# A change to a kernel

A Trainium2 kernel in Tile for eight cores. Each change is traced through the code before it is run; then its result is given, and at the end why.

## The inputs

From the reference program:

~~~python
D_MODEL = 2048
BATCH = 1
SEQ = 256
DEPTH = 1
CHUNK = 64
D_MIX = D_MODEL
GMLP_HEADS = 8
GMLP_HEAD_DIM = 128
GMLP_WIDTH = GMLP_HEADS * GMLP_HEAD_DIM
GMLP_BLOCK = 128
MLA_HEADS = 8
MLA_NOPE = 128
MLA_ROPE = 64
MLA_QK = MLA_NOPE + MLA_ROPE
MLA_V = 128
MLA_WIDTH = MLA_HEADS * MLA_V
MLA_Q_RANK = 512
MLA_KV_RANK = 256
ROPE_THETA = 10000.0
Q_BLOCK = 128
PEER_HEADS = 8
PEER_N_KEYS = 128
PEER_N_EXPERTS = PEER_N_KEYS * PEER_N_KEYS
PEER_D_KEY = 256
PEER_D_HALF = PEER_D_KEY // 2
PEER_TOPK = 16
PEER_TOKEN_BLOCK = 128
RMS_EPS = 1e-6
IN_COLS = 2 * GMLP_WIDTH + MLA_Q_RANK + MLA_KV_RANK + MLA_ROPE
SPLIT_POINTS = (2 * GMLP_WIDTH, 2 * GMLP_WIDTH + MLA_Q_RANK, 2 * GMLP_WIDTH + MLA_Q_RANK + MLA_KV_RANK)
kernel_name = "hybrid_gmlp_mla_peer_block"
_drawn_inputs = setup_float32
def setup_float32(seed: int = 0) -> dict:
    key = jax.random.key(0)
    ks = jax.random.split(key, 18)
    f32 = jnp.float32
    nrm = lambda k, shape, scale: jax.random.normal(k, shape, f32) * scale
    gain = lambda k, n: 1.0 + 0.05 * jax.random.normal(k, (DEPTH, n), f32)
    return {
        "x": nrm(ks[0], (BATCH, SEQ, D_MODEL), 1.0),
        "norm_mix_g": gain(ks[1], D_MODEL),
        "w_in": nrm(ks[2], (DEPTH, D_MODEL, IN_COLS), D_MODEL ** -0.5),
        "gmlp_vnorm_g": gain(ks[3], GMLP_WIDTH),
        "gmlp_ws": nrm(ks[4], (DEPTH, GMLP_HEADS, GMLP_BLOCK, GMLP_BLOCK), GMLP_BLOCK ** -0.5),
        "gmlp_bs": 1.0 + nrm(ks[5], (DEPTH, GMLP_HEADS, GMLP_BLOCK), 0.1),
        "mla_qnorm_g": gain(ks[6], MLA_Q_RANK),
        "mla_w_uq": nrm(ks[7], (DEPTH, MLA_Q_RANK, MLA_HEADS * MLA_QK), MLA_Q_RANK ** -0.5),
        "mla_kvnorm_g": gain(ks[8], MLA_KV_RANK),
        "mla_w_ukv": nrm(ks[9], (DEPTH, MLA_KV_RANK, MLA_HEADS * (MLA_NOPE + MLA_V)), MLA_KV_RANK ** -0.5),
        "mla_qk_q_g": gain(ks[10], MLA_QK),
        "mla_qk_k_g": gain(ks[11], MLA_QK),
        "w_out": nrm(ks[12], (DEPTH, D_MIX, D_MODEL), D_MIX ** -0.5),
        "norm_ffn_g": gain(ks[13], D_MODEL),
        "peer_w_q": nrm(ks[14], (DEPTH, D_MODEL, PEER_HEADS * PEER_D_KEY), D_MODEL ** -0.5),
        "peer_subkeys": nrm(ks[15], (DEPTH, PEER_HEADS, 2, PEER_N_KEYS, PEER_D_HALF), PEER_D_HALF ** -0.5),
        "peer_u": nrm(ks[16], (DEPTH, PEER_N_EXPERTS, D_MODEL), D_MODEL ** -0.5),
        "peer_v": nrm(ks[17], (DEPTH, PEER_N_EXPERTS, D_MODEL), PEER_HEADS ** -0.5),
    }
def setup_float32(seed=0):
    import zlib
    import numpy as np
    out = dict(_drawn_inputs(seed))
    spreads = {}
    factors = {'mla_qnorm_g': 4.453,
     'mla_kvnorm_g': 4.081,
     'mla_qk_q_g': 4.693,
     'mla_qk_k_g': 4.761,
     'gmlp_vnorm_g': 8.0,
     'gmlp_bs': 3.117,
     'norm_ffn_g': 3.927}
    for name, (base, spread) in spreads.items():
        noise = np.random.default_rng([zlib.crc32(name.encode()), seed]).standard_normal(out[name].shape)
        drawn = base * np.exp(spread * noise) if base else spread * noise
        out[name] = __import__('jax').numpy.asarray(drawn.astype(out[name].dtype))
    for name, factor in factors.items():
        out[name] = (out[name] * factor).astype(out[name].dtype)
    return out
def setup_inputs():
    return {k: jnp.asarray(v).astype(jnp.bfloat16) for k, v in setup_float32(0).items()}
~~~

## The kernel

This version passes the check below. Parts that the changes do not touch are left out, as marked.

~~~python
import numpy as np
import ml_dtypes
import concourse.bass as bass
from concourse import mybir
AL = mybir.AluOpType
AF = mybir.ActivationFunctionType
AX = mybir.AxisListType
BF = mybir.dt.bfloat16
F32 = mybir.dt.float32
U32 = mybir.dt.uint32
C8 = ("core_a", "core_b", "hbm")
EPS = 1e-6
# ... lines 13 to 33 left out
    for tt in range(2):
# ... lines 35 to 44 left out
def kernel(tc, ins, outs):
    nc = tc.nc
    out = outs[0]
    mm = nc.tensor.matmul
    tr = nc.tensor.transpose
    V, S, G, Q = nc.vector, nc.scalar, nc.gpsimd, nc.sync
    ET = mybir.EngineType
    import contextlib
    with contextlib.ExitStack() as es:
        P = es.enter_context(tc.sbuf_pool(name="sb", bufs=1))
        PT = es.enter_context(tc.psum_pool(name="pt", bufs=2))
        PP = es.enter_context(tc.psum_pool(name="pp", bufs=4))
        es.enter_context(nc.allow_non_contiguous_dma("small gains"))
        VR = es.enter_context(tc.sbuf_pool(name="vr", bufs=1))
        UR = es.enter_context(tc.sbuf_pool(name="ur", bufs=1))
        top = [36 * 1024, 28 * 1024, 20 * 1024, 0]
        def sb(shape, dt, name, **k):
            return P.tile(shape, dt, name=name, **k)
        def va(shape, dt, name, off=None):
            n = int(np.prod(shape[1:])) * (4 if dt in (F32, U32) else 2)
            n = (n + 31) // 32 * 32
            if off is None:
                z = int(name in ("pr", "prb", "x2T", "sq", "PTs", "qkT")) or 2 * int(name in ("qkR", "krr", "t1", "t2", "qkb")) or 3 * int(name in ("ctb", "stb", "u1", "uT", "krs", "t3", "t4", "bsB", "vm", "gB"))
                off = top[z]
                top[z] += n
                assert top[0] <= 56 * 1024 and top[1] <= 36 * 1024 and top[2] <= 28 * 1024 and top[3] <= 8192, (name, top)
            return VR.tile(shape, dt, name=name, offset=off)
        def ur(shape, dt, name, slot):
            return UR.tile(shape, dt, name=name, offset=slot * 4096)
        def pt():
            return PT.tile([128, 1024], BF, name="ptt", tag="ptt")
        def pp():
            return PP.tile([128, 512], F32, name="ppt", tag="ppt")
        def pu():
            return PT.tile([128, 512], F32, name="put", tag="put")
        def after(inst, prev):
            tc.add_manual_dep(
                inst.ins, prev.ins.name,
                mybir.DependencyInfo(mybir.DependencyClass.Sync, mybir.DependencyReason.DATA), reason="load order",
            )
        identF = sb([128, 128], F32, "identF")
        G.memset(identF[:], 0.0)
        G.affine_select(
            out=identF[:], in_=identF[:], pattern=[[-1, 128]], compare_op=AL.not_equal, fill=1.0, base=0, channel_multiplier=1
# ... lines 89 to 94 stand in the diff
        G.memset(mhalf[:], -0.5)
        onesF = sb([128, 128], F32, "onesF")
        G.memset(onesF[:], 1.0)
        ones = sb([128, 128], BF, "ones")
        G.memset(ones[:], 1.0)
        zrow = va([1, 128], BF, "zrow")
        krow = va([1, 2, 256], BF, "krow")
        io16 = sb([128, 16, 16], BF, "io16")
        ioC = sb([128, 128, 16], BF, "ioC")
        def rpow(dst, src, n):
            G.tensor_tensor(out=dst, in0=src, in1=mhalf[0 : src.shape[0], 0:n], op=AL.pow)
        T = [sb([128, 8, 256], BF, f"T{i}") for i in range(4)]
        stC = sb([8, 256], F32, "stC")
        stV = sb([8, 256], F32, "stV")
        x2A = [sb([128, 8, 256], BF, f"x2A{m}") for m in range(2)]
        st2A = sb([8, 256], F32, "st2A")
        R4 = [sb([128, 48], BF, f"R4_{i}") for i in range(2)]
        cAll, mixA, mixB = T[0], T[1], T[2]
        Gr = [T[0], T[1]]
        RS = [T[2], T[3]]
        shared = [*T, stC, stV, *x2A, st2A, *R4]
        cc = es.enter_context(
            tc.collective(replica_groups=[list(range(8))], shared_outs=[t[:] for t in shared], sems=16)
        )
        sems = list(cc.sems)
        es.enter_context(tc.manual_schedule(engines={ET.PE, ET.Activation, ET.DVE, ET.SP}))
        def bcast(dst, src, **pat):
            s = sems.pop(0)
            inc = cc.remote_dma_broadcast_einops(dst, src, remote_sem=s, **pat)
            cc.wait_inc(s, inc, acquire=[dst])
        x_sb = va([128, 2, 2048], BF, "x_sb", 0)
        xin = ins["x"]
        for tt in range(2):
            Q.dma_start(out=x_sb[:, tt, :], in_=xin[0, tt * 128 : tt * 128 + 128, :])
        gmix = va([128, 16], BF, "gmix")
        S.dma_start(out=gmix[:], in_=ins["norm_mix_g"][0, :].rearrange("(p k) -> p k", k=16))
        S.dma_start(out=grow[0:4, :], in_=ins["mla_qnorm_g"][0, :].rearrange("(k p) -> k p", p=128))
        S.dma_start(out=grow[4:6, :], in_=ins["mla_kvnorm_g"][0, :].rearrange("(k p) -> k p", p=128))
        S.dma_start(out=grow[6:8, 0:64], in_=ins["mla_kvnorm_g"][0, 192:256].partition_broadcast(2))
        pid = Q.partition_id()
        win = va([128, 16, 384], BF, "win", 8192)
        w_in = ins["w_in"]
        def wcols(off):
            return w_in[0, :, bass.ds(off, 128)].rearrange("(p k) c -> p k c", k=16)
        c6 = (pid + 2) >> 3
        c7 = (pid + 1) >> 3
        wc = wcols(nc.s_assert_within(2048 + pid * 128 - c6 * 64 - c7 * 128, 2048, 2752))
# ... lines 142 to 147 stand in the diff
        cst = va([128, 260], F32, "cst")
        ctab = nc.inline_tensor(_consts(), name="ctab")
        Q.dma_start(out=cst[:], in_=ctab[:])
        brow = va([1, 2, 128], BF, "brow")
        Q.dma_start(out=brow[:, 0, :], in_=ins["gmlp_vnorm_g"][0:1, :])
        Q.dma_start(out=brow[:, 1, :], in_=ins["gmlp_bs"][0, 0:1, :])
# ... lines 154 to 159 stand in the diff
        Q.dma_start(out=wuq[:], in_=ins["mla_w_uq"][0, :, :].rearrange("(k p) c -> p k c", p=128))
        wukv = va([128, 2, 256], BF, "wukv")
        Q.dma_start(out=wukv[:], in_=ins["mla_w_ukv"][0, :, :].rearrange("(k p) c -> p k c", p=128))
        gate1 = []
        gate1.append(Q.dma_start(out=win[:, :, 0:128], in_=wcols(pid * 128)))
        gffn = sb([128, 2], BF, "gffn")
        gate1.append(Q.dma_start(out=gffn[:], in_=ins["norm_ffn_g"][0, :].rearrange("(p m) -> p m", m=2)))
        sk = va([128, 2, 128], BF, "sk")
        gate1.append(Q.dma_start(out=sk[:], in_=ins["peer_subkeys"][0, 0, :, :, :].rearrange("h n d -> n h d")))
        wout = va([128, 16, 256], BF, "wout", 57344)
        woutr = ins["w_out"][0, :, :].rearrange("(k p) c -> p k c", p=128)
        gate1.append(Q.dma_start(out=wout[:, 0:8, :], in_=woutr[:, 0:8, :]))
        xc = va([128, 2, 256], BF, "xc")
        gate1.append(Q.dma_start(out=xc[:], in_=xin[0, :, bass.ds(pid * 256, 256)].rearrange("(a p) c -> p a c", p=128)))
        gate1.append(Q.dma_start(out=wout[:, 8:16, :], in_=woutr[:, 8:16, :]))
        G.memset(zrow[:], 0.0)
        G.memset(zrow[:, 0:64], 1.0)
        G.memset(krow[:], 0.0)
        G.memset(krow[:, 0, 64:256], -1e30)
        G.memset(krow[:, 1, 192:256], -1e30)
        G.iota(io16[:], [[0, 16], [1, 16]], base=0, channel_multiplier=0, allow_small_or_imprecise_dtypes=True)
        G.iota(ioC[:], [[1, 128], [0, 16]], base=0, channel_multiplier=0, allow_small_or_imprecise_dtypes=True)
        UT = [None] * 16
        ust = [None] * 16
        Vt = [None] * 16
        wq = sb([128, 8, 2, 256], BF, "wq")
        def load_u(i):
            ust[i] = P.tile([128, 2048], BF, name="ust", tag="ust", bufs=2)
            return Q.dma_start(out=ust[i][:], in_=ins["peer_u"][0, i * 128 : i * 128 + 128, :])
        def trans_u(i, engines):
            UT[i] = ur([128, 16, 128], BF, f"UT{i}", i)
            for h in range(2):
                p = pt()
                for kk in range(8):
                    k = h * 8 + kk
                    R, m = k // 2, k % 2
                    tr(p[:, kk * 128 : kk * 128 + 128], ust[i][:, R * 256 + m : R * 256 + 256 : 2], ident[:])
                dst, src = UT[i][:, h * 8 : h * 8 + 8, :], p[:].rearrange("p (a b) -> p a b", a=8)
                if engines[h] == "v":
                    V.tensor_copy(dst, src)
                else:
                    S.copy(dst, src)
        def load_wq():
            return Q.dma_start(out=wq[:], in_=ins["peer_w_q"][0, :, :].rearrange("(r p m) c -> p r m c", p=128, m=2))
        def load_v(i):
            Vt[i] = VR.tile([128, 2048], BF, name=f"V{i}", offset=i * 4096)
# ... lines 206 to 214 stand in the diff
            S.activation(junk[:], x_sb[:, tt, :], AF.Square, scale=2048 ** -0.5, accum_out=ssx[:, tt : tt + 1])
        gmixf = va([128, 16], F32, "gmixf")
        V.tensor_copy(gmixf[:], gmix[:])
        gm1 = va([128, 16], F32, "gm1")
        V.tensor_scalar(out=gm1[:], in0=gmix[:], scalar1=-1.0, scalar2=None, op0=AL.add)
        xT = va([128, 16, 256], BF, "xT", 20480)
        for tt in range(2):
            for h in range(2):
                p = pt()
# ... lines 224 to 235 stand in the diff
        pc = pp()
        for k in range(16):
            mm(pc[:, 0:256], lhsT=win[:, k, 256:384], rhs=xT[:, k, :], start=k == 0, stop=False)
        rxp = pp()
        mm(rxp[:, 256:257], lhsT=grow[:], rhs=oh8[:], start=True, stop=True)
        for k in range(16):
            mm(pc[:, 0:256], lhsT=wd[:, k, :], rhs=xT[:, k, :], start=False, stop=k == 15)
        mm(rxp[:, 0:256], lhsT=onesF[:], rhs=dgx[:], start=True, stop=True)
        rxB = va([128, 256], F32, "rxB")
        gcol = va([128, 8], F32, "gcol")
        V.tensor_copy(rxB[:], rxp[:, 0:256])
        V.tensor_copy(gcol[:, 0:1], rxp[:, 256:257])
        c1 = va([128, 256], F32, "c1")
        V.tensor_tensor(out=c1[:], in0=pc[:, 0:256], in1=rxB[:], op=AL.mult)
        cT = va([128, 256], BF, "cT")
        g1 = V.tensor_scalar(out=cT[:], in0=c1[:], scalar1=gcol[:, 0:1], scalar2=None, op0=AL.mult)
# ... lines 252 to 401 stand in the diff
            msv = va([128, 2], F32, "msv")
# ... lines 403 to 408 stand in the diff
                mm(pr3[:, tt * 128 : tt * 128 + 128], lhsT=vs[:, tt, :], rhs=wsT[:], start=True, stop=True)
            av = va([128, 2, 128], F32, "av")
            V.scalar_tensor_tensor(
# ... lines 412 to 417 stand in the diff
        PTs = va([128, 3, 128], BF, "PTs")
        smx = va([128, 2], F32, "smx")
        ssm = va([128, 2], F32, "ssm")
        pr = va([128, 2, 256], F32, "pr")
        prb = va([128, 2, 256], BF, "prb")
        pS = [pp(), pp()]
        for tt in range(2):
            n = 128 * (tt + 1)
            q0 = tt * 128
            mm(pS[tt][:, 0:n], lhsT=zrow[:], rhs=krow[:, tt, 0:n], start=True, stop=False)
            mm(pS[tt][:, 0:n], lhsT=qkR[:, 0, q0 : q0 + 128], rhs=qkR[:, 1, 0:n], start=False, stop=False)
            mm(pS[tt][:, 0:n], lhsT=qkT[:, 0, q0 : q0 + 128], rhs=qkT[:, 1, 0:n], start=False, stop=True)
# ... lines 430 to 438 stand in the diff
            n = 128 * (tt + 1)
# ... lines 440 to 445 stand in the diff
            V.tensor_copy(PTs[:, tt : tt + tt + 1, :], pPT[:, tt * 128 : tt * 128 + n].rearrange("p (a b) -> p a b", b=128))
            for b in range(tt + 1):
                mm(pb2[:, q0 : q0 + 128], lhsT=vm[:, b, :], rhs=PTs[:, tt + b, :], start=b == 0, stop=b == tt)
# ... lines 449 to 457 stand in the diff
            for R in range(8):
# ... lines 459 to 470 stand in the diff
        S.activation(sq[:], x2T[:], AF.Square)
        pst = pp()
        for m in range(2):
            mm(pst[0:1, 0:256], lhsT=ones[:, 0:1], rhs=sq[:, m, :], start=m == 0, stop=m == 1)
        s2f = sb([1, 256], F32, "s2f")
        V.tensor_copy(s2f[:], pst[0:1, 0:256])
        bcast(st2A[:], s2f[:], repeat="R p t -> S (R p) t")
        p = pt()
        for h in range(2):
            tr(p[:, h * 128 : h * 128 + 128], sk[:, h, :], ident[:])
        skT = sb([128, 2, 128], BF, "skT")
        V.tensor_copy(skT[:], p[:, 0:256].rearrange("p (a b) -> p a b", a=2))
        trans_u(2, "vs")
        trans_u(3, "vs")
        x2r = sb([128, 2, 256], F32, "x2r")
        for tt in range(2):
            pr2 = pp()
            for m in range(2):
                tr(pr2[:, m * 128 : m * 128 + 128], x2T[:, m, tt * 128 : tt * 128 + 128], identF[:])
            V.tensor_copy(x2r[:, tt, :].rearrange("p (a b) -> p b a", b=2), pr2[:, 0:256].rearrange("p (b a) -> p b a", b=2))
        r2 = sb([128, 2], F32, "r2")
        r2s = sb([128, 2], F32, "r2s")
        dg = sb([128, 256], F32, "dg")
        rB = sb([128, 256], F32, "rB")
        def norm2():
            r2p = pp()
            for tt in range(2):
                mm(r2p[:, 256 + tt : 257 + tt], lhsT=st2A[:, tt * 128 : tt * 128 + 128], rhs=s2k[:], start=True, stop=True)
            V.tensor_scalar(out=r2s[:], in0=r2p[:, 256:258], scalar1=EPS, scalar2=None, op0=AL.add)
            rpow(r2[:], r2s[:], 2)
            for tt in range(2):
                V.tensor_scalar(out=dg[:, tt * 128 : tt * 128 + 128], in0=identF[:], scalar1=r2[:, tt : tt + 1], scalar2=None, op0=AL.mult)
            mm(r2p[:, 0:256], lhsT=onesF[:], rhs=dg[:], start=True, stop=True)
            V.tensor_copy(rB[:], r2p[:, 0:256])
        s2k = sb([8, 1], F32, "s2k")
        V.tensor_copy(s2k[:], cst[0:8, 259:260])
        A = sb([128, 16, 256], BF, "A")
        pas = {}
        def u_mm(i2):
            pa = pas[i2] = pu()
            for j in range(2):
                i = i2 * 2 + j
                for m in range(2):
                    for R in range(8):
                        mm(pa[:, j * 256 : j * 256 + 256], lhsT=UT[i][:, R * 2 + m, :], rhs=x2A[m][:, R, :], start=m + R == 0, stop=m + R == 8)
        def u_act(i2):
            at = P.tile([128, 2, 256], F32, name="at", tag="at", bufs=2)
            V.tensor_tensor(out=at[:], in0=pas[i2][:].rearrange("p (a b) -> p a b", a=2), in1=rB[:].unsqueeze(1).to_broadcast([128, 2, 256]), op=AL.mult)
            S.activation(A[:, i2 * 2 : i2 * 2 + 2, :], at[:], AF.Gelu_apprx_tanh)
# ... lines 520 to 537 left out
        def queries():
            pq2 = [pp(), pp()]
            for m in range(2):
                for h in range(2):
                    for R in range(8):
                        mm(pq2[h][:, 0:256], lhsT=wq[:, R, m, h * 128 : h * 128 + 128], rhs=x2A[m][:, R, :], start=m + R == 0, stop=m + R == 8)
            S.copy(qs[:, 0, :], pq2[0][:, 0:256])
            V.tensor_copy(qs[:, 1, :], pq2[1][:, 0:256])
        def scores(tt):
            pss[tt] = pp()
            for h in range(2):
                mm(pss[tt][:, h * 128 : h * 128 + 128], lhsT=qs[:, h, tt * 128 : tt * 128 + 128], rhs=skT[:, h, :], start=True, stop=True)
# ... lines 550 to 557 left out
        def topk_b(tt):
            V.tensor_copy(mif[:, tt, :, :], mi[:, tt, :, :])
            V.tensor_tensor(
                out=cand[:], in0=mv[:, tt, 0, :].unsqueeze(2).to_broadcast([128, 16, 16]),
                in1=mv[:, tt, 1, :].unsqueeze(1).to_broadcast([128, 16, 16]), op=AL.add,
# ... lines 563 to 570 left out
            V.tensor_scalar(out=nb[:, tt : tt + 1], in0=tv[:, tt, 0:1], scalar1=r2[:, tt : tt + 1], scalar2=-1.0, op0=AL.mult, op1=AL.mult)
            S.activation(ge[:, tt, :], tv[:, tt, :], AF.Exp, bias=nb[:, tt : tt + 1], scale=r2[:, tt : tt + 1], accum_out=gz[:, tt : tt + 1])
# ... lines 573 to 575 left out
            for h in range(2):
                V.tensor_tensor(out=ohs[:], in0=io16[:], in1=tijb[:, tt, h, :].unsqueeze(2).to_broadcast([128, 16, 16]), op=AL.is_equal)
                V.tensor_tensor(out=ohs[:], in0=ohs[:], in1=mif[:, tt, h, :].unsqueeze(1).to_broadcast([128, 16, 16]), op=AL.mult)
                V.tensor_reduce(out=e32[:, tt, h, :], in_=ohs[:], axis=AX.X, op=AL.add)
            V.tensor_copy(pk[:, tt, 0:2, :], e32[:, tt, :, :])
            V.reciprocal(gz[:, tt : tt + 1], gz[:, tt : tt + 1])
            V.tensor_scalar(out=pk[:, tt, 2, :], in0=ge[:, tt, :], scalar1=gz[:, tt : tt + 1], scalar2=None, op0=AL.mult)
        def send_pk(tt):
            pk_ps = pt()
            for a in range(3):
                tr(pk_ps[0:16, a * 128 : a * 128 + 128], pk[:, tt, a, :], ident[:])
            pkT = sb([16, 8, 3, 16], BF, f"pkT{tt}")
            V.tensor_copy(
                pkT[:].rearrange("p s a t -> p a s t"),
                pk_ps[0:16, 0:384].rearrange("p (a s t) -> p a s t", a=3, s=8),
            )
            bcast(R4[tt][:], pkT[:].rearrange("p s a t -> p s (a t)"), rearrange="R k S f -> S (R k) f")
        oh2, oh1, Gs = [None, None], [None, None], [None, None]
        def onehots(tt):
            oh2[tt] = ur([128, 128, 16], BF, f"oh2_{tt}", 4 + 2 * tt)
            oh1[tt] = ur([128, 128, 16], BF, f"oh1_{tt}", 5 + 2 * tt)
            bc = lambda o: R4[tt][:, o : o + 16].unsqueeze(1).to_broadcast([128, 128, 16])
            V.tensor_tensor(out=oh2[tt][:], in0=ioC[:], in1=bc(16), op=AL.is_equal)
            V.tensor_tensor(out=oh1[tt][:], in0=ioC[:], in1=bc(0), op=AL.is_equal)
            V.tensor_tensor(out=oh1[tt][:], in0=oh1[tt][:], in1=bc(32), op=AL.mult)
        def gates(tt):
            Gs[tt] = ur([128, 8, 16, 16], BF, f"Gs_{tt}", tt)
            for b in range(4):
                pg = pp()
                for t in range(4):
                    tk = b * 4 + t
                    mm(pg[:, t * 128 : t * 128 + 128], lhsT=oh2[tt][:, :, tk], rhs=oh1[tt][:, :, tk], start=True, stop=True)
                dst = Gs[tt][:, :, :, b * 4 : b * 4 + 4].rearrange("p c i t -> p (c i) t")
                src = pg[:].rearrange("p (t e) -> p e t", t=4)
                if b % 2:
                    V.tensor_copy(dst, src)
# ... lines 612 to 631 stand in the diff
        u_act(0)
        scores(0)
        scores(1)
        topk_a(0)
        trans_u(4, "ss")
        u_mm(1)
        trans_u(5, "ss")
        topk_b(0)
        u_act(1)
        trans_u(6, "ss")
        u_mm(2)
        send_pk(0)
        topk_a(1)
        trans_u(7, "ss")
        u_act(2)
        trans_u(8, "ss")
        u_mm(3)
        topk_b(1)
        trans_u(9, "ss")
        u_act(3)
        trans_u(10, "ss")
        u_mm(4)
        send_pk(1)
        trans_u(11, "vs")
        u_act(4)
        onehots(0)
        trans_u(12, "vs")
        u_mm(5)
        gates(0)
        u_act(5)
        trans_u(13, "vs")
        trans_u(14, "vs")
        u_mm(6)
        onehots(1)
# ... lines 666 to 675 stand in the diff
            for j in range(4):
                po = pp()
                for i in range(16):
                    mm(po[:], lhsT=H[tt][:, i, :], rhs=Vt[i][:, j * 512 : j * 512 + 512], start=i == 0, stop=i == 15)
                (V.tensor_copy if j % 2 else S.copy)(part[:, j * 512 : j * 512 + 512], po[:])
            bcast(RS[tt][:], part[:].rearrange("p (s f) -> p s f", s=8), rearrange="R p S f -> S p R f")
        for tt in range(2):
            pf = pu()
            for R in range(8):
                mm(pf[:, 0:256], lhsT=ident[:], rhs=RS[tt][:, R, :], start=R == 0, stop=R == 7)
            fin = sb([128, 256], BF, f"fin{tt}")
            V.tensor_tensor(out=fin[:], in0=pf[:, 0:256], in1=x2r[:, tt, :], op=AL.add)
            bcast(x2A[tt][:], fin[:], repeat="R p t -> S p R t")
            Q.dma_start(out=out[0, tt * 128 : tt * 128 + 128, :].rearrange("p (r c) -> p r c", r=8), in_=x2A[tt][:])
~~~

## The check

Each version is built for the chip and then run in the instruction-level simulator with its race detector on. The run must end, and the outputs must be finite and agree with the reference within bounds. A version can fail by a data race, a semaphore race, a deadlock, NaN or inf, wrong values, a read of memory that it has not written, or a refusal by the build. The simulator fills memory that was never written with NaN and refuses most reads of bytes that still belong to an earlier tile. Tile gives a tile its slot at its first write; tiles of one tag take their slots in the order in which the code first writes them, while other ready work may be reordered; a deadlock over slots is found when the kernel is built. The race detector takes semaphore waits and drains, with what follows from them, as order. Queue order serves between TensorE's matmuls and transposes, except in the row-tile case below; on another engine it does not order a compute instruction's write after an earlier compute instruction's read, whatever the distance. It also counts as data races, when nothing orders them, two engines on one PSUM bank and 32-partition quadrant, reads included; two matmuls from different row tiles of one tiling mode into one bank and quadrant; and two Pool instructions in which different Q7 cores both read or both write the same 16 partitions, the cores being counted from each operand's start partition. A wait on an engine's compute instruction covers its earlier compute instructions. Most reads of SBUF or PSUM bytes last written under another tensor's name are refused, padding included.

## Change 1, to the kernel above

~~~diff
--- before.py
+++ after.py
@@ -89,6 +89,8 @@
         )
         ident = sb([128, 128], BF, "ident")
         G.tensor_copy(ident[:], identF[:])
+        wz = va([128, 512], BF, "wz", 61440 - 4096)
+        V.memset(wz[:], 0.0)
         grow = va([8, 128], BF, "grow")
         G.memset(grow[:], 1.0)
         mhalf = sb([128, 16], F32, "mhalf")
@@ -142,6 +144,7 @@
         Q.dma_start(out=win[:, 0:8, 256:384], in_=wc[:, 0:8, :])
         Q.dma_start(out=win[:, 8:16, 256:384], in_=wc[:, 8:16, :])
         oh8 = va([8, 1], BF, "oh8")
+        own = sb([128, 8], BF, "own")
         eye8 = nc.inline_tensor(np.eye(8, dtype=_bf16), name="eye8")
         Q.dma_start(out=oh8[:], in_=eye8[:, bass.ds(pid, 1)])
         Q.dma_start(out=win[:, :, 128:256], in_=wcols(1024 + pid * 128))
@@ -154,6 +157,7 @@
         grw = va([1, 2, 192], BF, "grw")
         Q.dma_start(out=grw[:, 0, :], in_=ins["mla_qk_q_g"][0:1, :])
         Q.dma_start(out=grw[:, 1, :], in_=ins["mla_qk_k_g"][0:1, :])
+        Q.dma_start(out=own[:], in_=eye8[bass.ds(pid, 1), :].partition_broadcast(128) if False else eye8[bass.ds(pid, 1), :].to_broadcast([128, 8]))
         ws_sb = va([128, 128], BF, "ws_sb")
         Q.dma_start(out=ws_sb[:], in_=ins["gmlp_ws"][0, 0, :, :])
         wuq = va([128, 4, 192], BF, "wuq")
@@ -206,9 +210,11 @@
             return Q.dma_start(out=Vt[i][:], in_=ins["peer_v"][0, i * 128 : i * 128 + 128, :])
         for i in range(4):
             load_u(i)
-        load_wq()
-        for i in range(4, 16):
-            load_u(i)
+        wrm = pp()
+        def warm(n):
+            for _ in range(n):
+                mm(wrm[:, 0:512], lhsT=wz[:, 0:128], rhs=wz[:], start=True, stop=True)
+        warm(8)
         ssx = va([128, 2], F32, "ssx")
         junk = va([128, 2048], BF, "junk", 28672)
         for tt in range(2):
@@ -224,12 +230,12 @@
                 for kk in range(8):
                     tr(p[:, kk * 128 : kk * 128 + 128], x_sb[:, tt, h * 8 + kk : 2048 : 16], ident[:])
                 V.tensor_copy(xT[:, h * 8 : h * 8 + 8, tt * 128 : tt * 128 + 128], p[:].rearrange("p (a b) -> p a b", a=8))
+        rx = va([128, 2], F32, "rx")
+        V.tensor_scalar(out=ssx[:], in0=ssx[:], scalar1=EPS, scalar2=None, op0=AL.add)
+        rpow(rx[:], ssx[:], 2)
         wd = va([128, 16, 128], BF, "wd", 32768)
         for k in range(16):
             V.tensor_scalar(out=wd[:, k, :], in0=win[:, k, 256:384], scalar1=gm1[:, k : k + 1], scalar2=None, op0=AL.mult)
-        rx = va([128, 2], F32, "rx")
-        V.tensor_scalar(out=ssx[:], in0=ssx[:], scalar1=EPS, scalar2=None, op0=AL.add)
-        rpow(rx[:], ssx[:], 2)
         dgx = va([128, 256], F32, "dgx")
         for tt in range(2):
             V.tensor_scalar(out=dgx[:, tt * 128 : tt * 128 + 128], in0=identF[:], scalar1=rx[:, tt : tt + 1], scalar2=None, op0=AL.mult)
@@ -252,150 +258,154 @@
         for d in gate1:
             after(d, g1)
         bcast(cAll[:], cT[:], repeat="R p t -> S p R t")
-        sqc = va([128, 256], BF, "sqc")
-        S.activation(sqc[:], c1[:], AF.Square)
-        psc = pp()
-        mm(psc[0:1, 0:256], lhsT=ones[:, 0:1], rhs=sqc[:], start=True, stop=True)
-        sc1 = va([1, 256], F32, "sc1")
-        S.copy(sc1[:], psc[0:1, 0:256])
-        bcast(stC[:], sc1[:], repeat="R p t -> S (R p) t")
+        xg = ur([128, 16, 256], BF, "xg", 14)
         for k in range(16):
-            V.tensor_scalar(out=win[:, k, 128:256], in0=win[:, k, 128:256], scalar1=gmixf[:, k : k + 1], scalar2=None, op0=AL.mult)
+            if k % 2:
+                S.activation(xg[:, k, :], xT[:, k, :], AF.Copy, scale=gmixf[:, k : k + 1])
+            else:
+                V.tensor_scalar(out=xg[:, k, :], in0=xT[:, k, :], scalar1=gmixf[:, k : k + 1], scalar2=None, op0=AL.mult)
+            if k == 3:
+                sqc = va([128, 256], BF, "sqc")
+                S.activation(sqc[:], c1[:], AF.Square)
+                psc = pp()
+                mm(psc[0:1, 0:256], lhsT=ones[:, 0:1], rhs=sqc[:], start=True, stop=True)
+                sc1 = va([1, 256], F32, "sc1")
+                S.copy(sc1[:], psc[0:1, 0:256])
+                bcast(stC[:], sc1[:], repeat="R p t -> S (R p) t")
         pv = pp()
         for tt in range(2):
             for k in range(16):
-                mm(pv[:, tt * 128 : tt * 128 + 128], lhsT=xT[:, k, tt * 128 : tt * 128 + 128], rhs=win[:, k, 128:256], start=k == 0, stop=k == 15)
+                mm(pv[:, tt * 128 : tt * 128 + 128], lhsT=xg[:, k, tt * 128 : tt * 128 + 128], rhs=win[:, k, 128:256], start=k == 0, stop=k == 15)
         v_sb = va([128, 2, 128], BF, "v_sb")
         st = va([128, 2], F32, "st")
         jk = va([128, 2, 128], BF, "jk")
         for tt in range(2):
             S.activation(v_sb[:, tt, :], pv[:, tt * 128 : tt * 128 + 128], AF.Gelu_apprx_tanh, scale=rx[:, tt : tt + 1])
-        for tt in range(2):
-            V.scalar_tensor_tensor(
-                out=jk[:, tt, :], in0=v_sb[:, tt, :], scalar=1.0, in1=v_sb[:, tt, :], op0=AL.mult, op1=AL.mult,
-                accum_out=st[:, tt : tt + 1],
-            )
-        psv = pp()
-        for tt in range(2):
-            mm(psv[0:1, tt * 128 : tt * 128 + 128], lhsT=st[:, tt : tt + 1], rhs=identF[:], start=True, stop=True)
-        sv1 = va([1, 256], F32, "sv1")
-        V.tensor_copy(sv1[:], psv[0:1, 0:256])
-        bcast(stV[:], sv1[:], repeat="R p t -> S (R p) t")
         G.affine_select(
             out=ws_sb[:], in_=ws_sb[:], pattern=[[-1, 128]], compare_op=AL.is_ge, fill=0.0, base=0, channel_multiplier=1
         )
         p = pt()
         tr(p[:, 0:128], ws_sb[:], ident[:])
         wsT = va([128, 128], BF, "wsT")
-        V.tensor_copy(wsT[:], p[:, 0:128])
+        S.copy(wsT[:], p[:, 0:128])
         pb = pp()
         mm(pb[:, 0:128], lhsT=ones[0:1, :], rhs=brow[:, 1, :], start=True, stop=True)
         mm(pb[:, 128:256].rearrange("p (a b) -> p a b", a=2), lhsT=ones[0:1, :], rhs=grw[:, :, 128:192], start=True, stop=True)
         mm(pb[:, 256:257], lhsT=brow[:, 0, :], rhs=ones[0:1, 0:1], start=True, stop=True)
         for w in range(2):
             mm(pb[:, 257 + w : 258 + w], lhsT=grw[:, w, 0:128], rhs=ones[0:1, 0:1], start=True, stop=True)
-        V.tensor_copy(gcol[:, 1:4], pb[:, 256:259])
+        S.copy(gcol[:, 1:4], pb[:, 256:259])
         bsB = va([128, 128], F32, "bsB")
-        V.tensor_copy(bsB[:], pb[:, 0:128])
+        S.copy(bsB[:], pb[:, 0:128])
         gB = va([128, 2, 64], F32, "gB")
-        V.tensor_scalar(out=gB[:, 0, :], in0=pb[:, 128:192], scalar1=192 ** -0.5, scalar2=None, op0=AL.mult)
-        V.tensor_copy(gB[:, 1, :], pb[:, 192:256])
+        S.activation(gB[:, 0, :], pb[:, 128:192], AF.Copy, scale=192 ** -0.5)
+        S.copy(gB[:, 1, :], pb[:, 192:256])
         gqc = va([128, 1], F32, "gqc")
         V.scalar_tensor_tensor(out=gqc[:], in0=gcol[:, 2:3], scalar=192 ** -0.5, in1=gcol[:, 3:4], op0=AL.mult, op1=AL.mult)
         cosb = cst[:, 0:128].rearrange("p (a b) -> p a b", a=2)
         sinb = cst[:, 128:256].rearrange("p (a h b) -> p a h b", a=2, h=2)
         ctb = va([128, 2, 2, 64], F32, "ctb")
         stb = va([128, 2, 2, 2, 32], F32, "stb")
-        for w in range(2):
-            V.tensor_tensor(out=ctb[:, w, :, :], in0=cosb, in1=gB[:, w, :].unsqueeze(1).to_broadcast([128, 2, 64]), op=AL.mult)
+        for w in (1, 0):
+            G.tensor_tensor(out=ctb[:, w, :, :], in0=cosb, in1=gB[:, w, :].unsqueeze(1).to_broadcast([128, 2, 64]), op=AL.mult)
             for h in range(2):
-                V.tensor_tensor(
+                G.tensor_tensor(
                     out=stb[:, w, :, h, :], in0=sinb[:, :, h, :],
                     in1=gB[:, w, 32 - 32 * h : 64 - 32 * h].unsqueeze(1).to_broadcast([128, 2, 32]), op=AL.mult,
                 )
+        for tt in range(2):
+            V.scalar_tensor_tensor(
+                out=jk[:, tt, :], in0=v_sb[:, tt, :], scalar=1.0, in1=v_sb[:, tt, :], op0=AL.mult, op1=AL.mult,
+                accum_out=st[:, tt : tt + 1],
+            )
+        psv = pp()
+        for tt in range(2):
+            mm(psv[0:1, tt * 128 : tt * 128 + 128], lhsT=st[:, tt : tt + 1], rhs=identF[:], start=True, stop=True)
+        sv1 = va([1, 256], F32, "sv1")
+        S.copy(sv1[:], psv[0:1, 0:256])
+        bcast(stV[:], sv1[:], repeat="R p t -> S (R p) t")
         def rope(dst, src, w, t1, t2):
             for h in range(2):
                 V.tensor_tensor(out=t2[:, :, h * 32 : h * 32 + 32], in0=src[:, :, 32 - 32 * h : 64 - 32 * h], in1=stb[:, w, :, h, :], op=AL.mult)
             V.tensor_tensor(out=t1[:], in0=src, in1=ctb[:, w, :, :], op=AL.mult)
             V.tensor_tensor(out=dst, in0=t1[:], in1=t2[:], op=AL.add)
-        for k in range(16):
-            V.tensor_scalar(out=win[:, k, 0:128], in0=win[:, k, 0:128], scalar1=gmixf[:, k : k + 1], scalar2=None, op0=AL.mult)
-        pu_ = pp()
-        for k in range(16):
-            mm(pu_[:, 0:256], lhsT=win[:, k, 0:128], rhs=xT[:, k, :], start=k == 0, stop=k == 15)
-        u1 = va([128, 256], F32, "u1")
-        V.tensor_tensor(out=u1[:], in0=pu_[:, 0:256], in1=rxB[:], op=AL.mult)
-        uT = va([128, 256], BF, "uT")
-        S.activation(uT[:], u1[:], AF.Gelu_apprx_tanh)
         pq = pp()
         pkv = pp()
         pms = pp()
         for tt in range(2):
+            mm(pms[:, 128 + tt * 4 : 130 + tt * 4], lhsT=stC[:, tt * 128 : tt * 128 + 128], rhs=cst[0:8, 256:258], start=True, stop=True)
+        for tt in range(2):
             mm(pms[:, tt * 64 : tt * 64 + 64], lhsT=cAll[64:128, 6, tt * 128 : tt * 128 + 128], rhs=ident[64:128, 64:128], start=True, stop=True)
-        for tt in range(2):
-            mm(pms[:, 128 + tt * 4 : 130 + tt * 4], lhsT=stC[:, tt * 128 : tt * 128 + 128], rhs=cst[0:8, 256:258], start=True, stop=True)
         for tt in range(2):
             for k in range(2):
                 mm(pkv[:, tt * 256 : tt * 256 + 256], lhsT=cAll[:, 4 + k, tt * 128 : tt * 128 + 128], rhs=wukv[:, k, :], start=k == 0, stop=k == 1)
         for tt in range(2):
             for k in range(4):
                 mm(pq[:, tt * 192 : tt * 192 + 192], lhsT=cAll[:, k, tt * 128 : tt * 128 + 128], rhs=wuq[:, k, :], start=k == 0, stop=k == 3)
-        r3 = va([128, 2, 2], F32, "r3")
-        ms3 = va([128, 2, 2], F32, "ms3")
-        V.tensor_scalar(out=ms3[:], in0=pms[:, 128:136].rearrange("p (a b) -> p a b", a=2)[:, :, 0:2], scalar1=EPS, scalar2=None, op0=AL.add)
-        rpow(r3[:].rearrange("p a b -> p (a b)"), ms3[:].rearrange("p a b -> p (a b)"), 4)
-        kr = pms[:, 0:128].rearrange("p (a b) -> p a b", a=2)
+        M3 = va([128, 2, 2], F32, "M3")
+        V.tensor_scalar(out=M3[:], in0=pms[:, 128:136].rearrange("p (a b) -> p a b", a=2)[:, :, 0:2], scalar1=EPS, scalar2=None, op0=AL.add)
+        rkv = va([128, 2], F32, "rkv")
+        rpow(rkv[:], M3[:, :, 1], 2)
         krs = va([128, 2, 64], F32, "krs")
-        V.tensor_copy(krs[:], kr)
+        V.tensor_copy(krs[:], pms[:, 0:128].rearrange("p (a b) -> p a b", a=2))
         krr = va([128, 2, 64], F32, "krr")
         t1 = va([128, 2, 64], F32, "t1")
         t2 = va([128, 2, 64], F32, "t2")
-        sq3 = va([128, 2, 3], F32, "sq3")
+        ss = va([128, 3, 2], F32, "ss")
         jq = va([128, 192], BF, "jq")
         jq2 = va([128, 128], BF, "jq2")
         vm = va([128, 2, 128], BF, "vm")
         qkb = va([128, 2, 2, 192], BF, "qkb")
+        Mi = va([128, 2], F32, "Mi")
+        V.reciprocal(Mi[:], M3[:, :, 1])
+        for tt in range(2):
+            S.activation(jq2[:], pkv[:, tt * 256 : tt * 256 + 128], AF.Square, accum_out=ss[:, 1, tt : tt + 1])
         for tt in range(2):
             V.scalar_tensor_tensor(
                 out=jk[:, 0, 0:64], in0=krs[:, tt, :], scalar=1.0, in1=krs[:, tt, :], op0=AL.mult, op1=AL.mult,
-                accum_out=sq3[:, tt, 2:3],
+                accum_out=ss[:, 2, tt : tt + 1],
             )
-        for tt in range(2):
-            S.activation(jq2[:], pkv[:, tt * 256 : tt * 256 + 128], AF.Square, scale=r3[:, tt, 1:2], accum_out=sq3[:, tt, 1:2])
         pq3 = pq[:, 0:384].rearrange("p (a b) -> p a b", a=2)
-        for tt in range(2):
-            S.activation(jq[:], pq[:, tt * 192 : tt * 192 + 192], AF.Square, scale=r3[:, tt, 0:1], accum_out=sq3[:, tt, 0:1])
+        V.tensor_tensor(out=ss[:, 1, :], in0=ss[:, 1, :], in1=Mi[:], op=AL.mult)
+        V.tensor_tensor(out=ss[:, 1, :], in0=ss[:, 1, :], in1=ss[:, 2, :], op=AL.add)
+        V.tensor_scalar(out=ss[:, 1, :], in0=ss[:, 1, :], scalar1=1.0 / 192, scalar2=EPS, op0=AL.mult, op1=AL.add)
+        ak = va([128, 2], F32, "ak")
+        rpow(ak[:], ss[:, 1, :], 2)
+        for tt in range(2):
+            S.activation(jq[:], pq[:, tt * 192 : tt * 192 + 192], AF.Square, accum_out=ss[:, 0, tt : tt + 1])
         rope(krr[:], krs[:], 1, t1, t2)
         V.tensor_copy(qkb[:, :, 0, 0:128], pq3[:, :, 0:128])
-        aqk = va([128, 2, 2], F32, "aqk")
-        V.tensor_tensor(out=sq3[:, :, 1:2], in0=sq3[:, :, 1:2], in1=sq3[:, :, 2:3], op=AL.add)
-        V.tensor_scalar(out=sq3[:, :, 0:2], in0=sq3[:, :, 0:2], scalar1=1.0 / 192, scalar2=EPS, op0=AL.mult, op1=AL.add)
-        G.tensor_tensor(out=aqk[:], in0=sq3[:, :, 0:2], in1=mhalf[:, 0:4].rearrange("p (a b) -> p a b", a=2), op=AL.pow)
         t3 = va([128, 2, 64], F32, "t3")
         t4 = va([128, 2, 64], F32, "t4")
+        a2k = va([128, 2], F32, "a2k")
+        V.tensor_tensor(out=a2k[:], in0=ak[:], in1=rkv[:], op=AL.mult)
+        for tt in range(2):
+            S.activation(qkb[:, tt, 1, 0:128], pkv[:, tt * 256 : tt * 256 + 128], AF.Copy, scale=a2k[:, tt : tt + 1])
+            V.tensor_scalar(out=qkb[:, tt, 1, 128:192], in0=krr[:, tt, :], scalar1=ak[:, tt : tt + 1], scalar2=None, op0=AL.mult)
+        V.tensor_scalar(out=ss[:, 2, :], in0=M3[:, :, 0], scalar1=EPS, scalar2=None, op0=AL.mult)
+        V.scalar_tensor_tensor(out=ss[:, 0, :], in0=ss[:, 0, :], scalar=1.0 / 192, in1=ss[:, 2, :], op0=AL.mult, op1=AL.add)
+        a2q = va([128, 2], F32, "a2q")
+        rpow(a2q[:], ss[:, 0, :], 2)
         rope(qkb[:, :, 0, 128:192], pq3[:, :, 128:192], 0, t3, t4)
         pT = pt()
         for tt in range(2):
-            tr(pT[:, tt * 128 : tt * 128 + 128], qkb[:, tt, 0, 0:128], ident[:])
-            tr(pT[0:64, 256 + tt * 128 : 384 + tt * 128], qkb[:, tt, 0, 128:192], ident[:])
+            tr(pT[:, tt * 128 : tt * 128 + 128], qkb[:, tt, 1, 0:128], ident[:])
+        for tt in range(2):
+            tr(pT[0:64, 256 + tt * 128 : 384 + tt * 128], qkb[:, tt, 1, 128:192], ident[:])
         qkT = va([128, 2, 256], BF, "qkT")
-        V.tensor_scalar(out=qkT[:, 0, :], in0=pT[:, 0:256], scalar1=gqc[:], scalar2=None, op0=AL.mult)
         qkR = va([64, 2, 256], BF, "qkR")
-        V.tensor_copy(qkR[:, 0, :], pT[0:64, 256:512])
-        for tt in range(2):
-            S.activation(vm[:, tt, :], pkv[:, tt * 256 + 128 : tt * 256 + 256], AF.Copy, scale=r3[:, tt, 1:2])
-        a2 = va([128, 2, 2], F32, "a2")
-        V.tensor_tensor(out=a2[:], in0=aqk[:], in1=r3[:], op=AL.mult)
-        for tt in range(2):
-            S.activation(qkb[:, tt, 1, 0:128], pkv[:, tt * 256 : tt * 256 + 128], AF.Copy, scale=a2[:, tt, 1:2])
-            V.tensor_scalar(out=qkb[:, tt, 1, 128:192], in0=krr[:, tt, :], scalar1=aqk[:, tt, 1:2], scalar2=None, op0=AL.mult)
-        pT = pt()
-        for tt in range(2):
-            tr(pT[0:64, 256 + tt * 128 : 384 + tt * 128], qkb[:, tt, 1, 128:192], ident[:])
-            tr(pT[:, tt * 128 : tt * 128 + 128], qkb[:, tt, 1, 0:128], ident[:])
         S.copy(qkT[:, 1, :], pT[:, 0:256])
+        pT2 = pt()
+        for tt in range(2):
+            tr(pT2[:, tt * 128 : tt * 128 + 128], qkb[:, tt, 0, 0:128], ident[:])
+        for tt in range(2):
+            tr(pT2[0:64, 256 + tt * 128 : 384 + tt * 128], qkb[:, tt, 0, 128:192], ident[:])
+        V.tensor_scalar(out=qkT[:, 0, :], in0=pT2[:, 0:256], scalar1=gqc[:], scalar2=None, op0=AL.mult)
         V.tensor_copy(qkR[:, 1, :], pT[0:64, 256:512])
-        def gmlp():
+        V.tensor_copy(qkR[:, 0, :], pT2[0:64, 256:512])
+        for tt in range(2):
+            S.activation(vm[:, tt, :], pkv[:, tt * 256 + 128 : tt * 256 + 256], AF.Copy, scale=rkv[:, tt : tt + 1])
+        def gmlp_a():
             pr3 = pp()
             for tt in range(2):
                 mm(pr3[:, 256 + tt : 257 + tt], lhsT=stV[:, tt * 128 : tt * 128 + 128], rhs=cst[0:8, 258:259], start=True, stop=True)
@@ -403,6 +413,8 @@
             V.tensor_scalar(out=msv[:], in0=pr3[:, 256:258], scalar1=EPS, scalar2=None, op0=AL.add)
             rv = va([128, 2], F32, "rv")
             rpow(rv[:], msv[:], 2)
+            return pr3, rv
+        def gmlp_b(pr3, rv):
             vs = va([128, 2, 128], BF, "vs")
             for tt in range(2):
                 V.tensor_scalar(out=vs[:, tt, :], in0=v_sb[:, tt, :], scalar1=rv[:, tt : tt + 1], scalar2=None, op0=AL.mult)
@@ -412,6 +424,15 @@
                 out=av[:], in0=pr3[:, 0:256].rearrange("p (a b) -> p a b", a=2), scalar=gcol[:, 1:2],
                 in1=bsB[:].unsqueeze(1).to_broadcast([128, 2, 128]), op0=AL.mult, op1=AL.add,
             )
+            pu_ = pp()
+            for k in range(16):
+                mm(pu_[:, 0:256], lhsT=win[:, k, 0:128], rhs=xg[:, k, :], start=k == 0, stop=k == 15)
+            u1 = va([128, 256], F32, "u1")
+            V.tensor_tensor(out=u1[:], in0=pu_[:, 0:256], in1=rxB[:], op=AL.mult)
+            uT = va([128, 256], BF, "uT")
+            S.activation(uT[:], u1[:], AF.Gelu_apprx_tanh)
+            return av, uT
+        def gmlp_c(av, uT):
             aT = va([128, 256], BF, "aT")
             V.tensor_tensor(out=aT[:], in0=av[:].rearrange("p a b -> p (a b)"), in1=uT[:], op=AL.mult)
             bcast(mixA[:], aT[:], repeat="R p t -> S p R t")
@@ -430,9 +451,9 @@
         for tt in range(2):
             n = 128 * (tt + 1)
             V.tensor_reduce(out=smx[:, tt : tt + 1], in_=pS[tt][:, 0:n], axis=AX.X, op=AL.max, negate=True)
-            V.tensor_tensor(out=smx[:, tt : tt + 1], in0=smx[:, tt : tt + 1], in1=a2[:, tt, 0:1], op=AL.mult)
-            S.activation(pr[:, tt, 0:n], pS[tt][:, 0:n], AF.Exp, bias=smx[:, tt : tt + 1], scale=a2[:, tt, 0:1], accum_out=ssm[:, tt : tt + 1])
-        gmlp()
+            V.tensor_tensor(out=smx[:, tt : tt + 1], in0=smx[:, tt : tt + 1], in1=a2q[:, tt : tt + 1], op=AL.mult)
+            S.activation(pr[:, tt, 0:n], pS[tt][:, 0:n], AF.Exp, bias=smx[:, tt : tt + 1], scale=a2q[:, tt : tt + 1], accum_out=ssm[:, tt : tt + 1])
+        ga = gmlp_a()
         pPT = pt()
         pb2 = pp()
         for tt in range(2):
@@ -440,6 +461,10 @@
             q0 = tt * 128
             V.reciprocal(ssm[:, tt : tt + 1], ssm[:, tt : tt + 1])
             V.tensor_scalar(out=prb[:, tt, 0:n], in0=pr[:, tt, 0:n], scalar1=ssm[:, tt : tt + 1], scalar2=None, op0=AL.mult)
+        gb = gmlp_b(*ga)
+        for tt in range(2):
+            n = 128 * (tt + 1)
+            q0 = tt * 128
             for b in range(tt + 1):
                 s = tt + b
                 tr(pPT[:, s * 128 : s * 128 + 128], prb[:, tt, b * 128 : b * 128 + 128], ident[:])
@@ -449,9 +474,12 @@
         bT = va([128, 256], BF, "bT")
         V.tensor_copy(bT[:], pb2[:, 0:256])
         bcast(mixB[:], bT[:], repeat="R p t -> S p R t")
+        gmlp_c(*gb)
         gffnf = sb([128, 2], F32, "gffnf")
         V.tensor_copy(gffnf[:], gffn[:])
         px = [pu(), pu()]
+        trans_u(0, "sv")
+        trans_u(1, "sv")
         x2T = va([128, 2, 256], F32, "x2T")
         x2g = sb([128, 2, 256], BF, "x2g")
         for m in range(2):
@@ -459,12 +487,10 @@
                 mm(px[m][:, 0:256], lhsT=wout[:, R, m::2], rhs=mixA[:, R, :], start=R == 0, stop=False)
             for tt in range(2):
                 mm(px[m][:, tt * 128 : tt * 128 + 128], lhsT=xc[:, tt, m::2], rhs=ident[:], start=False, stop=False)
-        trans_u(0, "ss")
-        trans_u(1, "ss")
         for m in range(2):
             for R in range(8):
                 mm(px[m][:, 0:256], lhsT=wout[:, 8 + R, m::2], rhs=mixB[:, R, :], start=False, stop=R == 7)
-            V.tensor_scalar(out=x2g[:, m, :], in0=px[m][:, 0:256], scalar1=gffnf[:, m : m + 1], scalar2=None, op0=AL.mult)
+            g2 = V.tensor_scalar(out=x2g[:, m, :], in0=px[m][:, 0:256], scalar1=gffnf[:, m : m + 1], scalar2=None, op0=AL.mult)
             bcast(x2A[m][:], x2g[:, m, :], repeat="R p t -> S p R t")
             S.copy(x2T[:, m, :], px[m][:, 0:256])
         sq = va([128, 2, 256], BF, "sq")
@@ -612,20 +638,27 @@
                 else:
                     S.copy(dst, src)
             bcast(Gr[tt][:], Gs[tt][:].rearrange("p c i t -> p c (i t)"), rearrange="R p S f -> S p R f")
-        H = [None, None]
-        def hmul(tt):
-            H[tt] = ur([128, 16, 128], BF, f"H{tt}", 2 + tt)
-            Grv = Gr[tt][:].rearrange("p r (i t) -> p r i t", i=16)
-            for R in range(8):
-                V.tensor_tensor(
-                    out=H[tt][:, :, R * 16 : R * 16 + 16], in0=A[:, :, tt * 128 + R * 16 : tt * 128 + R * 16 + 16],
-                    in1=Grv[:, R, :, :], op=AL.mult,
-                )
+        H = [ur([128, 16, 128], BF, f"H{tt}", 2 + tt) for tt in range(2)]
+        def hmul(tt, a, b):
+            V.tensor_tensor(
+                out=H[tt][:, a:b, :].rearrange("p i (r t) -> p i r t", r=8),
+                in0=A[:, a:b, tt * 128 : tt * 128 + 128].rearrange("p i (r t) -> p i r t", r=8),
+                in1=Gr[tt][:].rearrange("p r (i t) -> p i r t", i=16)[:, a:b, :, :], op=AL.mult,
+            )
+        after(load_wq(), g2)
+        nv = 0
         vd = []
-        for i in range(16):
+        def next_v():
+            i = len(vd)
             vd.append(load_v(i))
             if i >= 2:
                 after(vd[i], vd[i - 2])
+        for i in range(4, 16):
+            load_u(i)
+            if i >= 6:
+                next_v()
+        while len(vd) < 16:
+            next_v()
         u_mm(0)
         queries()
         norm2()
@@ -666,10 +699,15 @@
         u_act(6)
         trans_u(15, "vs")
         gates(1)
+        hmul(0, 0, 4)
+        hmul(0, 4, 8)
         u_mm(7)
+        hmul(0, 8, 12)
+        hmul(0, 12, 14)
         u_act(7)
-        hmul(0)
-        hmul(1)
+        hmul(0, 14, 16)
+        for a in range(0, 16, 4):
+            hmul(1, a, a + 4)
         flip = 0
         for tt in range(2):
             part = ur([128, 2048], BF, f"part_{tt}", 8 + tt)
~~~

### Trace

1. The hunks in order.
 - `wz` [128,512] BF in pool VR at offset 57344 (1024 bytes), zeroed on DVE.
 - `own` [128,8] and its DMA from `eye8`.
 - `load_wq` and `load_u(4..15)` leave the early code; `wrm` (tag ppt) and `warm(8)` come in.
 - `rx` is computed ahead of `wd`.
 - `xg` (UR slots 14 and 15) carries gain-scaled x in place of scaled `win`; the stC send sits inside its loop.
 - PSUM copies of `pb` go to ScalarE, the `ctb`/`stb` products to Pool, and the stV send later.
 - q/k norms are rewritten with `M3, rkv, ss, Mi, ak, a2k, a2q`; k is transposed into `pT`, q into `pT2`.
 - `gmlp` splits into a, b, c; `pu_` moves into b, and mixA is sent after mixB.
 - `trans_u(0)` and `trans_u(1)` move before the `px` matmuls; `g2` is named.
 - `hmul` uses four-row blocks, V loads interleave with u loads, and `hmul(0, ...)` moves earlier.

2. `wz` and `wout`. `wout` also starts at 57344 (8192 bytes), and its DMA is written in the code before `warm(8)` reads `wz`. Can the DMA land under the warm matmuls, or can the build lock up? A slot is taken at first write and freed after all accessors. The DMA also carries `after(d, g1)`, and `g1` reads `c1`, made from `pc`, whose matmuls follow `warm(8)` on TensorE. The warm matmuls need only the memset. So memset, warm, `pc`, `g1`, `wout` is a chain without a cycle, and both halves of `wout` are written before their reads. All 512 columns of `wz` are written before use.

3. `own`. The `partition_broadcast` branch is dead under `if False`. The live one takes [1,8] to [128,8] with a zero step on a DRAM source, and the Trainium skill's DMA page lets a source repeat. Each destination element is named once. `own` has no printed reader, so it can spoil nothing.

4. VR space, as `va` asserts a bound. Region 0 holds 20480 bytes. The printed members, rounded to 32:
 - zrow to xc (zrow 256, krow 1024, gmix 32, grow 256, cst 1056, brow 512, oh8 32, grw 768, ws_sb 256, wuq 1536, wukv 1024, sk 512, xc 1024): 8288.
 - ssx to cT (32, 64, 64, 32, 1024, 1024, 32, 1024, 512): 12096.
 - sqc, sc1, v_sb, st, jk, sv1, wsT, gqc: 16000.
 - seven new small tiles: 224; jq and jq2: 640, giving 16864.
 - msv, rv, vs, av, aT, smx, ssm, bT: 2688, giving 19552.
 This is 64 more than before and 928 under the limit. Left-out lines cannot be counted, but the growth is only 64. Regions 1, 2 and 3 keep their names and sizes.

5. `xg`. 16*256*2 = 8192 bytes at slot 14 ends at 65536, the end of slot 15. Every k from 0 to 15 is written, even on DVE and odd on ScalarE, each from `xT` and `gmixf`. The last read is the `pu_` matmul in `gmlp_b`. UT14 takes the bytes at `trans_u(14)`, much later on TensorE. `pv` and `pu_` now pair `xg` with raw `win`, so the gain is applied exactly once. `xT` ends here, before `krr` and `t1` reuse 20480 onward.

6. ppt slots, four in all. First writes run wrm, pc, rxp, psc, pv, pb, psv, pms, pkv, pq, pS0, pS1, pr3, pu_, pb2.
 - First trip: pv needs `wrm`, which is free after warm.
 - Middle: pq needs one of pv, pb, psv, all read by earlier ScalarE work.
 - pS1 and pr3 need pms, pkv or pq; their last readers are `krs`, `vm` and the q rope, all before `gmlp_a`.
 - Last: pb2 is created before `pu_` but first written after it. At that point pS0, pS1, pr3 and pu_ may hold the slots, and pS0 is freed by its Exp, which needs nothing from pb2. No cycle.

7. ptt slots, two. `pT` and `pT2` live together; `pPT` waits for the copies out of `pT`, printed earlier. `trans_u(0)` then takes two tiles in turn. put: `px` takes both buffers and u_mm(0) waits for its `x2T` copies. No loop.

8. Order of the three small `pms` groups. `stC` (K=8, row 0) now precedes `cAll[64:128]` (K=64, row 64) in one bank. Is that two row tiles of one mode? The 8-row and 64-row operands are not of one mode. Each group is one matmul with start on its own columns; clearing bits leaves data. `M3` reads columns 128, 129, 132, 133, all written.

9. The algebra. With M = mean+eps, the old q scale is r/sqrt(r²S/192+eps), r² = 1/M. That equals 1/sqrt(S/192+eps·M), which `a2q` computes with `ss[:, 2, :] = M3[:, :, 0] * EPS`. For k, `ss[:, 1, :]*Mi` restores r²S, the rope sum is added, then `ak`, and `a2k = ak*rkv`. `ss[:, 2, :]` is overwritten on DVE after the add that read it; Tile tracks that WAR. `qkT[:, 1]`/`qkR[:, 1]` take `pT` (k) and index 0 takes `pT2` (q), as the score matmuls expect.

10. Engines and banks. Pool's new `ctb`/`stb` operands are SBUF and all start at partition 0, so cores keep their own partitions. `pT` is read by ScalarE and DVE; Tile orders same-bank accesses. ScalarE `Copy` with a [128,1] scale is legal.

11. SP queue: gate1, load_u(0..3), load_wq, load_u(4), load_u(5), then u6, V0, u7, V1, ..., u15, V9, V10..V15. load_u(2) waits for trans_u(0), now ahead of `px`. load_wq waits for `g2`, which needs `wout`, queued earlier. load_u(6) waits for trans_u(4), after `queries()`, whose `wq` was queued before it. V0 overlays region 3, done before `u_mm(0)`. V14 overlays `wout`, done at `g2`. No cycle.

12. Collectives. Sixteen sends still meet sixteen semaphores; all cores swap mixB and mixA alike. Gr[0] overwrites cAll on a peer only after R4[0] came from that peer, whose cAll reads precede it. The final write of `x2A` follows RS, which follows all of H, hence `u_act(7)` and `u_mm(7)`.

13. `hmul`. Operands are [128,4,8,16]: steps for Gr are i 16, r 256, t 1. Is three free dims too many for tensor_tensor? The Trainium skill's DVE operand page describes the tensor_tensor layout as three 3-D patterns, with partitions carried apart by the channel count (SBUF page), so it fits. Blocks 0:4 (u_act 0, 1), 4:8 (2, 3), 8:12 (4, 5), 12:14 (6), 14:16 (7) each follow their writer; for tt=1, a = 0, 4, 8, 12 covers 16. H0 and H1 lie on UT2 and UT3, last read in u_mm(1). Creating H early takes no slot before its first write.

14. Weighing. No fault remains. The riskiest new access is `warm` on `wz` beneath `wout`, closed by `after(d, g1)` with `g1` behind `warm(8)` through `pc`. Residual risk lies in rounding through bf16 `xg` and in builder treatment of the broadcast DMA. The forecast is a pass.

Verdict before the run: it passes the check (chance of passing: 82 in 100).

### Result

The version passed the check.

## Why change 1 passed

A near version deadlocked:

~~~text
concourse.bass_interp.DeadlockException: Deadlock detected!
Tile bsB_453 (needed by I-454, InstTensorCopy from kernel.py::299) is waiting for a slot of tag 'offset=0 bytes=512 bufs=1 align_bytes=32' of pool 'vr' (bufs=1); live tiles on the bytes of that tag's free slots: xg_378.
Tile ust_247 (needed by I-248, InstDMACopy from kernel.py::192) is waiting for a slot of tag 'ust' (without tag= or offset=, a tile's tag is its name) of pool 'sb' (bufs=2); all of that tag's slots are held by ust_243, ust_245.
[cut]
~~~

From that version to this one:

~~~diff
--- before.py
+++ after.py
@@ -259,5 +259,5 @@
             after(d, g1)
         bcast(cAll[:], cT[:], repeat="R p t -> S p R t")
-        xg = va([128, 16, 256], BF, "xg", 0)
+        xg = ur([128, 16, 256], BF, "xg", 14)
         for k in range(16):
             if k % 2:
~~~

The place most easily broken is the lifetime of `xg`. Change 1 keeps it alive until the `pu_` matmuls in `gmlp_b`, after the attention scores. `xg = ur([128, 16, 256], BF, "xg", 14)` puts its 8192 bytes at 57344 to 65536 of pool `ur`. The next tiles there, UT14 and UT15, are first written in `trans_u(14)` and `trans_u(15)`, long after `pu_`.

The near version put `xg` at offset 0 of `vr`, the 8192 bytes that `va` hands to `bsB`, `gB`, `ctb`, `stb` and the other region 3 names. `bsB`, the first of them, is the 512 bytes at offset 0 that the message names, with `xg_378` live on them. `S.copy(bsB[:], pb[:, 0:128])` must wait until `pu_` has read `xg`. ScalarE and TensorE keep code order under `manual_schedule`. The `gB` copies follow `bsB`; `ctb`, `stb`, the ropes and the transposes into `pT` need `gB`; and `pu_` follows those transposes. That closes the cycle.

The `ust` line is likely a consequence: `load_u(2)` needs `trans_u(0)`, queued on TensorE after `pu_`. The deciding rule, that a tile's first write waits for the tile live on its bytes, is the message's. The cycle was found in the build, so no program existed.

On a chip. No chip run of this version is shown, and a pass in the simulator leaves that open.

The trace in hindsight. The forecast was right. Step 5 decided it: it names the last reader of `xg`, "the `pu_` matmul in `gmlp_b`", and finds the next user of the bytes later. It names only UT14, which takes 57344 to 61440; UT15 takes the other half in `trans_u(15)`, later still. Step 14 ranked `warm` on `wz` above this access.

One count is false: step 8 speaks of three small `pms` groups, but the diff prints two loops of two, so four groups of one matmul each; its argument does not use the number. Steps 1 and 13 also give the `hmul` blocks as four rows, though `hmul(0, 12, 14)` and `hmul(0, 14, 16)` take two, as the list in step 13 shows. The sums in step 4 recount to 19552 and 928, on printed tiles only; it says that the left-out lines are uncounted. The result settles, for the build and simulator only, the two doubts left in step 14, bf16 `xg` and the broadcast DMA, and the operand-shape question of step 13. Step 8's reading of row tiles agrees with the clean run.

To carry over. When a change delays the last read of a tile placed at a fixed offset, check every tile first written after it in program order on its bytes: if one must be written before that read can issue on an engine kept in code order, the build deadlocks.
